# A change to a kernel

A Trainium2 kernel in raw Bass for eight cores. Each change is traced through the code before it is run; then its result is given, and at the end why.

## The inputs

From the reference program:

~~~python
D_MODEL = 1024
BATCH = 8
SEQ = 4096
DEPTH = 2
EPS = 1e-6
N_BRANCH = 4
BRANCH_WIDTH = D_MODEL // 2
GRID_W = 64
FNET_GROUPS = 4
FNET_GROUP_DIM = BRANCH_WIDTH // FNET_GROUPS
NAT_HEADS = 8
NAT_HEAD_DIM = BRANCH_WIDTH // NAT_HEADS
WIN_ROWS = 8
WIN_COLS = 16
CONV_WIDTH = 31
CONV_PAD = CONV_WIDTH // 2
CHUNK = 128
SGU_GROUPS = 4
SGU_GROUP_DIM = BRANCH_WIDTH // SGU_GROUPS
W_ = BRANCH_WIDTH
IN_SPLITS = (W_, 4 * W_, 6 * W_, 8 * W_, 12 * W_)
IN_COLS = 12 * W_ + N_BRANCH * D_MODEL
def setup_inputs(seed: int = 0) -> dict:
    key = jax.random.key(seed)
    ks = jax.random.split(key, 16)
    f32 = jnp.float32
    L, D, W = DEPTH, D_MODEL, BRANCH_WIDTH
    return {
        "x": jax.random.normal(ks[0], (BATCH, SEQ, D), f32),
        "norm_g": 1.0 + 0.02 * jax.random.normal(ks[1], (L, D), f32),
        "w_in": jax.random.normal(ks[2], (L, D, IN_COLS), f32) * D ** -0.5,
        "nat_rpb": 0.02 * jax.random.normal(ks[3], (L, NAT_HEADS, 2 * WIN_ROWS - 1, 2 * WIN_COLS - 1), f32),
        "conv_w": jax.random.normal(ks[4], (L, CONV_WIDTH, W), f32) * CONV_WIDTH ** -0.5,
        "conv_b": 0.01 * jax.random.normal(ks[5], (L, W), f32),
        "conv_ln_g": 1.0 + 0.02 * jax.random.normal(ks[6], (L, W), f32),
        "conv_ln_b": 0.01 * jax.random.normal(ks[7], (L, W), f32),
        "sgu_ln_g": 1.0 + 0.02 * jax.random.normal(ks[8], (L, W), f32),
        "sgu_ln_b": 0.01 * jax.random.normal(ks[9], (L, W), f32),
        "sgu_w": jax.random.normal(ks[10], (L, SGU_GROUPS, CHUNK, CHUNK), f32) * CHUNK ** -0.5,
        "sgu_b": 1.0 + 0.02 * jax.random.normal(ks[11], (L, SGU_GROUPS, CHUNK), f32),
        "w_branch": jax.random.normal(ks[12], (L, N_BRANCH, W, D), f32) * W ** -0.5,
        "w_out": jax.random.normal(ks[13], (L, D, D), f32) * D ** -0.5,
        "final_g": 1.0 + 0.02 * jax.random.normal(ks[14], (D,), f32),
    }
~~~

## The kernel

This version passes the check below. Parts that the changes do not touch are left out, as marked.

~~~python
import contextlib
import numpy as np
import ml_dtypes
import concourse.bass as bass
import concourse.mybir as mybir
from concourse.bass_utils import run_bass_kernel_spmd
F32 = mybir.dt.float32
BF16 = mybir.dt.bfloat16
AF = mybir.ActivationFunctionType
ALU = mybir.AluOpType
NPBF = ml_dtypes.bfloat16
T = 4096
D = 1024
W = 512
L = 2
EPS = 1e-6
def host_consts():
    c = {}
    c["ident"] = np.eye(128, dtype=np.float32).astype(NPBF)
# ... lines 20 to 22 left out
    c["cs128"] = np.concatenate([np.cos(ang) * s128, np.sin(ang) * s128], axis=1).astype(NPBF)
    t1 = np.arange(64)
    phi = 2 * np.pi * np.outer(t1, t1) / 64.0
    C, S = np.cos(phi) / 8.0, np.sin(phi) / 8.0
    f1 = np.zeros((128, 128), np.float64)
    f1[0:64, 0:64] = C
    f1[64:128, 0:64] = -S
    f1[0:64, 64:128] = S
    f1[64:128, 64:128] = C
    c["f1"] = f1.astype(NPBF)
# ... lines 33 to 36 left out
    dft = np.concatenate([np.cos(th) / 8.0, -np.sin(th) / 8.0], axis=0)
    c["dft"] = dft.reshape(128, 4096).astype(NPBF)
    c["ones512"] = np.full((128, 128), 1.0 / 512.0, np.float32).astype(NPBF)
    stk = np.zeros((128, 32), np.float32)
    stk[np.arange(128), np.arange(128) % 32] = 1
    c["stack32"] = stk
    c["neghalf"] = np.full((128, 4), -0.5, np.float32)
    return c
def conv_taps(w):
    w = np.concatenate([w, np.zeros((L, 1, W), np.float32)], axis=1)
# ... lines 47 to 54 left out
        for at, r0, k_row0, nrow in ((0, 24, 20, 16), (512, 0, 0, 12), (896, 56, 52, 12)):
# ... lines 56 to 71 left out
    def tick(self, name, key, by=1):
        self.n[name] = self.n.get(name, 0) + by
        self.count[name, key] = self.n[name]
        return by
# ... lines 76 to 79 left out
    def at(self, name, key):
        return 1 if self.first is None else self.first.count[name, key]
# ... lines 82 to 87 left out
def write(book):
# ... lines 89 to 91 left out
    x_in = din("x", [T, D])
    ng_in = din("norm_g_bc", [L, 128, D])
    fg_in = din("final_g_bc", [128, D])
    win_in = din("w_in", [L, D, 10240])
    wbr_in = din("w_branch", [L, 4 * W, D])
    wout_in = din("w_out", [L, D, D])
# ... lines 98 to 103 left out
    c_ident = din("c_ident", [128, 128], BF16)
    c_cs128 = din("c_cs128", [128, 256], BF16)
    c_f1 = din("c_f1", [128, 128], BF16)
    c_dft = din("c_dft", [128, 4096], BF16)
    c_ones512 = din("c_ones512", [128, 128], BF16)
    c_neghalf = din("c_neghalf", [128, 4])
    c_stack32 = din("c_stack32", [128, 32])
    out_t = nc.dram_tensor("out", [T, D], F32, kind="ExternalOutput")
# ... lines 112 to 120 left out
    thm_d = scratch("thm", [4 * D, T])
    ys_d = scratch("ys", [4 * W, T])
    x1_d = scratch("x1", [T, D], F32)
    stack = contextlib.ExitStack()
    NBF = 103 * 1024
    SB = stack.enter_context(nc.sbuf_tensor("sb", [128, NBF], BF16))
    SBF = SB.bitcast(F32)
    PSH = [stack.enter_context(nc.psum_tensor("ps%d" % i, [128, 512], F32)) for i in range(8)]
    PS = [p[:] for p in PSH]
    PSB = [p.bitcast(BF16)[:] for p in PSH]
    class Arena:
        def __init__(self, base=0):
            self.off = base
        def bf(self, n):
            o = self.off
            self.off += (n + 31) // 32 * 32
            assert self.off <= NBF, self.off
            return SB[:, o:o + n]
        def f32(self, n):
            o = self.off
            self.off += (2 * n + 31) // 32 * 32
            assert self.off <= NBF, self.off
            return SBF[:, o // 2:o // 2 + n]
    A0 = Arena()
    ident = A0.bf(128)
    cs128 = A0.bf(256)
    f1 = A0.bf(128)
    ones512 = A0.bf(128)
    neghalf = A0.f32(4)
    eps_t = A0.f32(1)
    dft = A0.bf(4096)
    dftv = dft.rearrange("p (a b) -> p a b", b=64)
    BASE = A0.off
    TOP0 = NBF - (16 * D + 8 * D + 32 * 512)
    TOPW = NBF - 16 * D
    _AT = Arena(TOP0)
# ... lines 157 to 163 stand in the diff
    aT = A1.bf(4 * T).rearrange("p (g t) -> p g t", g=4)
    wbuf = [A1.bf(8 * 512).rearrange("p (k c) -> p k c", k=8) for _ in range(2)]
    SH = A1.off
    g_bc = A1.f32(D)
    xt = [A1.f32(D) for _ in range(8)]
    sqj = [A1.bf(D) for _ in range(4)]
    hb = [A1.bf(D) for _ in range(8)]
    ms = [A1.f32(4) for _ in range(2)]
    rstd = [A1.f32(4) for _ in range(2)]
    A3 = Arena(SH)
    stage = [A3.bf(T) for _ in range(2)]
    thb_ = [A3.bf(512) for _ in range(2)]
    vst = [A3.bf(512) for _ in range(4)]
    vsts_ = [A3.f32(6) for _ in range(4)]
    vmv = [A3.f32(2) for _ in range(4)]
    vve = [A3.f32(1) for _ in range(4)]
    rs3s = [A3.f32(1) for _ in range(4)]
    SH3 = A3.off
    A2 = Arena(A3.off)
    Qs = A2.bf(64 * 128)
    Ass = [A2.bf(128 * 64) for _ in range(2)]
    XW = 540
    A5 = Arena(NBF - 22112)
    X4s = [A5.bf(16 * XW).rearrange("p (g t) -> p g t", g=16) for _ in range(2)]
    taps = A5.bf(128 * 32).rearrange("p (j c) -> p j c", c=32)
    cws = A5.f32(128)
    stack32 = A5.f32(32)
    cv = [A5.f32(3) for _ in range(4)]
    hg = [A5.f32(1) for _ in range(4)]
    hbv = [A5.f32(1) for _ in range(4)]
# ... lines 194 to 236 left out
    def by_tile(out, src):
        return (out.rearrange("p (c r w) -> p r c w", c=4, r=8), src.rearrange("p (r c w) -> p r c w", c=4, r=8))
# ... lines 239 to 247 left out
    xt7 = [A7.f32(D) for _ in range(4)]
    sq7s = [A7.f32(D) for _ in range(2)]
    ms7s = [A7.f32(1) for _ in range(2)]
    rs7s = [A7.f32(1) for _ in range(2)]
    fg_bc = A7.f32(D)
# ... lines 253 to 259 left out
    S = Sems()
    tick, frees, at = book.tick, book.frees, book.at
    PHASES = 5
    xsrc = [x_in, x1_d]
# ... lines 264 to 300 left out
    def stage1_blocks(grp):
        return ([grp - 1] if grp >= 1 else []) + ([7] if grp == 7 else [])
    def evac_by(kind, idx, g, blk):
        return "dve" if blk % 2 == 0 else "act"
    with nc.Block() as block:
        @block.tensor
        def _(e):
            holder = [None] * 8
            turn = [0]
            side = [0]
            def bank(key, b=None, of=8):
                if b is None:
                    b = turn[0] % of
                    turn[0] = (b + 1) % of
                if holder[b] is not None:
                    name, v = book.freed(holder[b])
                    if name:
                        e.wait_ge(S[name], v)
                holder[b] = key
                book.put_bank(key, b)
                return b
            def side_bank(key):
                side[0] = (side[0] + 1) % 4
                return bank(key, 4 + side[0])
            def phase_end(p):
                e.drain().then_inc(S["phase_over"], 1)
                e.wait_ge(S["phase_over"], 5 * (p + 1))
            def zrows(l, idx, i):
                b = bank(("z", l, idx, 0, i), of=4)
                for k in range(8):
                    ins = e.matmul(PS[b], lhsT=hT[:, k, i * 128:(i + 1) * 128], rhs=wbuf[POS[idx] % 2][:, k, :],
                                   start=(k == 0), stop=(k == 7))
                ins.then_inc(S["projected"], tick("projected", (l, idx, 0, i)))
            def zgroup(l, idx, g, blk, of=4):
                b = bank(("z", l, idx, g, blk), of=of)
                wv, c0 = wbuf[POS[idx] % 2], g * 128
                if idx in (4, 5):
                    wv, c0 = wbuf[POS[4 + g // 2] % 2], (idx - 4) * 256 + g % 2 * 128
                for k in range(8):
# ... lines 340 to 346 stand in the diff
                e.wait_ge(S["weights_loaded0"], at("weights_loaded0", (l, 0)))
                for grp in range(8):
                    for i in range(grp * 4, grp * 4 + 4):
                        b = bank(("tr", l, i), 4 + i % 4)
                        e.wait_ge(S["h_scaled"], at("h_scaled", (l, i)))
                        for c in range(8):
                            ins = e.transpose(out=PSB[b][:, c * 128:(c + 1) * 128],
                                              in_=hb[i % 8][:, c * 128:(c + 1) * 128], identity=ident)
                        ins.then_inc(S["h_turned"], tick("h_turned", (l, i)))
                    for blk in stage1_blocks(grp):
                        e.wait_ge(S["hT_by_act"], at("hT_by_act", (l, 4 * blk + 2)))
                        e.wait_ge(S["hT_by_dve"], at("hT_by_dve", (l, 4 * blk + 3)))
                        for g in range(4):
                            zgroup(l, 0, g, blk, 4)
                phase_end(P0)
                def inputs():
                    for g in range(4):
                        if g % 2 == 0:
                            wn = "weights_loaded%d" % (POS[4 + g // 2] % 2)
                            e.wait_ge(S[wn], at(wn, (l, 4 + g // 2)))
                        for blk in range(8):
                            for idx in (4, 5):
                                zgroup(l, idx, g, blk)
                                yield
                    e.wait_ge(S["weights_loaded%d" % (POS[6] % 2)], at("weights_loaded%d" % (POS[6] % 2), (l, 6)))
                    for n in range(32):
                        zgroup(l, 6, n // 8, n % 8)
                        yield
                    e.wait_ge(S["weights_loaded%d" % (POS[7] % 2)], at("weights_loaded%d" % (POS[7] % 2), (l, 7)))
                    for i in range(32):
                        zrows(l, 7, i)
                        yield
                def fourier():
                    for g in range(4):
                        Qv = Qs.rearrange("p (t m) -> p t m", m=128)
                        Av = Ass[g % 2].rearrange("p (m k) -> p m k", k=64)
                        for tb in range(16):
                            b = side_bank(("f", l, g, tb))
                            for j in range(4):
                                lh = aT[:, g, tb * 4 + j:T:64]
                                e.matmul(PS[b][0:64, j * 128:(j + 1) * 128], lhsT=lh, rhs=cs128[:, 0:128], start=True, stop=True)
                                ins = e.matmul(PS[b][64:128, j * 128:(j + 1) * 128], lhsT=lh, rhs=cs128[:, 128:256],
                                               start=True, stop=True)
                            ins.then_inc(S["fourier_step"], tick("fourier_step", (l, g, tb)))
                            yield
                        e.wait_ge(S["fourier_by_dve"], at("fourier_by_dve", (l, g, 14)))
                        e.wait_ge(S["fourier_by_act"], at("fourier_by_act", (l, g, 15)))
                        for mb in range(16):
                            b = side_bank(("f", l, g, 16 + mb))
                            for j in range(8):
                                lh = Qv[:, :, mb * 8 + j]
                                e.matmul(PS[b][0:64, j * 64:(j + 1) * 64], lhsT=lh, rhs=f1[:, 0:64], start=True, stop=True)
                                ins = e.matmul(PS[b][64:128, j * 64:(j + 1) * 64], lhsT=lh, rhs=f1[:, 64:128], start=True, stop=True)
                            ins.then_inc(S["fourier_step"], tick("fourier_step", (l, g, 16 + mb)))
                            yield
                        e.wait_ge(S["fourier_by_dve"], at("fourier_by_dve", (l, g, 30)))
                        e.wait_ge(S["fourier_by_act"], at("fourier_by_act", (l, g, 31)))
                        for kb in range(8):
                            b = side_bank(("f", l, g, 32 + kb))
                            for j in range(8):
                                k1 = kb * 8 + j
                                ins = e.matmul(PS[b][:, j * 64:(j + 1) * 64], lhsT=Av[:, :, k1], rhs=dftv[:, k1, :],
                                               start=True, stop=True)
# ... lines 410 to 415 stand in the diff
                for kind, idx in CHUNKS:
                    wn = "weights_loaded%d" % (POS[idx] % 2)
                    e.wait_ge(S[wn], at(wn, (l, idx)))
                    for g in range(4):
                        for blk in range(8):
                            zgroup(l, idx, g, blk)
                phase_end(P0 + 1)
                def proj():
                    for idx in (11, 1, 2, 3, 9):
                        wn = "weights_loaded%d" % (POS[idx] % 2)
                        e.wait_ge(S[wn], at(wn, (l, idx)))
                        for n in range(32):
                            if idx == 3:
                                zrows(l, idx, n)
                            else:
                                zgroup(l, idx, n // 8, n % 8, 4)
                            yield
                def conv():
                    e.wait_ge(S["taps_built"], at("taps_built", l))
                    for blk in range(10):
                        for g in range(4):
                            if g == 0 and 1 <= blk <= 8:
                                e.wait_ge(S["conv_out"], at("conv_out", (l, blk - 1, 3)))
                                b = side_bank(("mean", l, blk - 1))
                                for c in range(4):
                                    ins = e.matmul(PS[b], lhsT=ones512, rhs=cxbs[(blk - 1) % 2][:, c, :], start=(c == 0), stop=(c == 3))
                                ins.then_inc(S["conv_mean_sum"], tick("conv_mean_sum", (l, blk - 1)))
                            if g == 1 and 1 <= blk <= 8:
                                e.wait_ge(S["conv_squared"], at("conv_squared", (l, blk - 1)))
                                b = side_bank(("sq", l, blk - 1))
                                for c in range(4):
                                    ins = e.matmul(PS[b], lhsT=ones512, rhs=sqb[:, c, :], start=(c == 0), stop=(c == 3))
                                ins.then_inc(S["conv_square_sum"], tick("conv_square_sum", (l, blk - 1)))
                            if blk < 8:
                                xn = "conv_x_loaded%d" % (blk % 2)
                                e.wait_ge(S[xn], at(xn, (l, blk, 3)))
# ... lines 452 to 490 left out
                def attention():
                    for s in range(131):
                        if s < 128:
# ... lines 494 to 513 left out
                            for h in range(2):
                                e.matmul(PS[4 + h][:, 0:nk], lhsT=ident, rhs=tab[:, 3 * h + KIND[c], at0:at0 + nk], start=False,
                                         stop=True).then_inc(S["scores"], tick("scores", (l, s, h)))
                        if 2 <= s < 130:
# ... lines 518 to 521 left out
                            for h in range(2):
                                for k in range(len(key_groups(j))):
                                    ins = e.transpose(out=PSB[b][:, (4 * h + k) * 128:(4 * h + k + 1) * 128],
                                                      in_=Ps[u % 3][h][:, k * 128:(k + 1) * 128], identity=ident)
# ... lines 526 to 547 left out
                    next(parts[part], None)
                phase_end(P0 + 3)
                turn[0] = 0
                e.wait_ge(S["merge_weights_loaded"], 16 * 2 * (l + 1))
                def outproj(blk):
                    mT = mTs[blk % 2]
                    e.wait_ge(S["merged"], at("merged", (l, blk, 7)))
                    for tt in range(4):
                        for hf in range(2):
                            b = bank(("o", l, blk, tt, hf))
                            for kd in range(8):
                                ins = e.matmul(PS[b], lhsT=mT[:, kd, tt * 128:(tt + 1) * 128],
                                               rhs=wo[:, kd, hf * 512:(hf + 1) * 512], start=(kd == 0), stop=(kd == 7))
                            ins.then_inc(S["out_projected"], tick("out_projected", (l, blk, tt, hf)))
                for blk in range(8):
                    ysb = ysbs[blk % 2]
                    e.wait_ge(S["ys_loaded%d" % (blk % 2)], at("ys_loaded%d" % (blk % 2), (l, blk, 1)))
                    for dg in range(8):
                        for n in range(4):
                            b = bank(("p", l, blk, dg, n))
                            for kc in range(4):
                                ins = e.matmul(PS[b], lhsT=wbr[:, n * 4 + kc, dg * 128:(dg + 1) * 128],
                                               rhs=ysb[:, n * 4 + kc, :], start=(kc == 0), stop=(kc == 3))
                            ins.then_inc(S["branch_projected"], tick("branch_projected", (l, blk, dg, n)))
                        if dg == 3 and blk > 0:
                            outproj(blk - 1)
                outproj(7)
                phase_end(P0 + 4)
        @block.scalar
        def _(e):
# ... lines 578 to 588 stand in the diff
                            e.wait_ge(S["mean_square"], at("mean_square", (l, grp - 2)))
                        if i >= 4:
# ... lines 591 to 596 stand in the diff
                        e.activation(out=hT[:, :, i * 128:(i + 1) * 128],
                                     in_=PSB[b][:, 0:1024].rearrange("p (k t) -> p k t", k=8), func=AF.Copy).then_inc(
                            S["hT_by_act"], frees("hT_by_act", (l, i), ("tr", l, i)))
                    for blk in stage1_blocks(grp):
                        for g in range(4):
                            if (g + blk) % 2 == 0:
                                e.wait_ge(S["projected"], at("projected", (l, 0, g, blk)))
                                e.activation(out=aT[:, g, bs512(blk)], in_=PS[book.bank(("z", l, 0, g, blk))],
                                             func=AF.Copy).then_inc(
                                    S["a_by_act"], frees("a_by_act", (l, g, blk), ("z", l, 0, g, blk)))
                phase_end(P0)
                def inputs():
                    for t in range(32):
                        yield
                        key = ("z", l, 5, t // 8, t % 8)
                        if t >= 2:
                            e.wait_ge(S["tanh_used"], at("tanh_used", (l, t - 2)))
                        e.wait_ge(S["projected"], at("projected", key[1:]))
                        e.activation(out=thb_[t % 2], in_=PS[book.bank(key)], func=AF.Tanh, scale=0.5).then_inc(
                            S["tanh_done"], frees("tanh_done", (l, t), key))
                        yield
                    for n in range(32):
                        g, blk = n // 8, n % 8
                        sb_ = stage_slot(6, g)
                        if blk == 0:
                            e.wait_ge(S["stage_stored%d" % sb_], at("stage_stored%d" % sb_, stage_prev(l, 6, g)))
                        if blk % 2 == 1:
                            key = ("z", l, 6, g, blk)
                            e.wait_ge(S["projected"], at("projected", key[1:]))
                            e.activation(out=stage[sb_][:, bs512(blk)], in_=PS[book.bank(key)], func=AF.Copy).then_inc(
                                S["stage_by_act"], frees("stage_by_act", key[1:], key))
                        yield
                def fourier():
                    for g in range(4):
                        As = Ass[g % 2]
                        for st in range(40):
                            if st % 2 == 1:
                                e.wait_ge(S["fourier_step"], at("fourier_step", (l, g, st)))
                                src = PS[book.bank(("f", l, g, st))]
# ... lines 636 to 639 left out
                                else:
                                    out = aT[:, g, :].rearrange("p (k2 k1) -> p k1 k2", k1=64)[:, (st - 32) * 8:(st - 31) * 8, :]
                                    src = src.rearrange("p (j k2) -> p j k2", k2=64)
                                e.activation(out=out, in_=src, func=AF.Copy).then_inc(
# ... lines 644 to 648 left out
                for kind, idx in CHUNKS:
                    for n in range(32):
# ... lines 651 to 654 left out
                        e.activation(out=thb_[t % 2], in_=PS[book.bank(key)], func=AF.Tanh, scale=0.5).then_inc(
                            S["tanh_done"], tick("tanh_done", (l, t)))
                phase_end(P0 + 1)
                def gate(idx, t0):
                    for n in range(32):
# ... lines 660 to 663 left out
                        e.activation(out=thb_[t % 2], in_=PS[book.bank(key)], func=AF.Tanh, scale=0.5).then_inc(
                            S["tanh_done"], tick("tanh_done", (l, t)))
                        yield
                def proj():
                    yield from gate(11, 96)
                    for idx in (1, 2):
                        for n in range(32):
# ... lines 671 to 674 left out
                            if blk % 2 == 1:
                                key = ("z", l, idx, g, blk)
                                e.wait_ge(S["projected"], at("projected", key[1:]))
                                out, src = stage[sb_][:, bs512(blk)], PS[book.bank(key)]
                                if idx == 1:
                                    out, src = by_tile(out, src)
                                e.activation(out=out, in_=src, func=AF.Copy, scale=(0.125 if idx == 1 else 1.0)).then_inc(
# ... lines 682 to 692 left out
                def conv():
                    e.wait_ge(S["conv_gains"], at("conv_gains", (l, 3)))
                    for blk in range(10):
                        for s in range(4):
                            if blk < 8:
# ... lines 698 to 702 left out
                                e.activation(out=cxbs[blk % 2][:, s, :], in_=PS[book.bank(("c", l, blk, s))], func=AF.Identity,
                                             scale=0.5, bias=cv[s][:, 0:1]).then_inc(
                                    S["conv_out"], frees("conv_out", (l, blk, s), ("c", l, blk, s)))
                            if s == 2 and 1 <= blk <= 8:
# ... lines 707 to 712 left out
                                e.activation(out=rstd5, in_=var5, func=AF.Exp, scale=-0.5).then_inc(
                                    S["conv_rstd"], tick("conv_rstd", (l, blk - 1)))
                            if s < 2 and blk >= 2:
                                for g in (2 * s, 2 * s + 1):
# ... lines 717 to 719 left out
                                    e.activation(out=th5s[g], in_=t5s[g], func=AF.Tanh, scale=hg[g], bias=hbv[g])
                                    e.activation(out=y5s[g], in_=t5s[g], func=AF.Identity, scale=hg[g], bias=hbv[g]).then_inc(
# ... lines 722 to 728 left out
                def logits():
                    for n in range(256):
# ... lines 731 to 736 left out
                        e.activation(out=stage[sb_][:, bs512(blk)], in_=PS[book.bank(key)], func=AF.Tanh, scale=0.5).then_inc(
# ... lines 738 to 763 left out
                        e.dma_start(out=ysbs[blk % 2][:, hf * 8:(hf + 1) * 8, :],
                                    in_=ys_d.ap()[hf * 1024:(hf + 1) * 1024, bs512(blk)].rearrange("(j p) t -> p j t", p=128)
                                    ).then_inc(S[ysn], tick(ysn, (l, blk, hf), 16))
                def outproj(blk):
                    for tt in range(4):
                        i = blk * 4 + tt
                        b2 = i % 2
                        if l == L - 1:
                            e.wait_ge(S["out_tile"], at("out_tile", (l, i, 1)))
                            if i >= 2:
                                e.wait_ge(S["out_mean_square"], at("out_mean_square", i - 2))
                            e.activation(out=sq7s[b2], in_=xt7[i % 4], func=AF.Square).then_inc(
                                S["out_squared"], tick("out_squared", i))
                            e.wait_ge(S["out_normed"], at("out_normed", i))
                        else:
                            e.wait_ge(S["out_tile"], at("out_tile", (l, i, 1)))
                        on = "out_stored%d" % (i % 4)
                        e.dma_start(out=xdst[l].ap()[i * 128:(i + 1) * 128, :], in_=xt7[i % 4]).then_inc(
                            S[on], tick(on, (l, i), 16))
                load_ys(0)
                for blk in range(8):
                    if blk + 1 < 8:
                        load_ys(blk + 1)
                    if blk > 0:
                        outproj(blk - 1)
                outproj(7)
                phase_end(P0 + 4)
        @block.vector
        def _(e):
            def phase_end(p):
                e.drain().then_inc(S["phase_over"], 1)
# ... lines 795 to 812 stand in the diff
                                      in_=PSB[4 + i % 4][:, 0:1024].rearrange("p (k t) -> p k t", k=8)).then_inc(
                            S["hT_by_dve"], frees("hT_by_dve", (l, i), ("tr", l, i)))
                    for blk in stage1_blocks(grp):
                        for g in range(4):
                            if (g + blk) % 2 == 1:
                                e.wait_ge(S["projected"], at("projected", (l, 0, g, blk)))
                                e.tensor_copy(out=aT[:, g, bs512(blk)], in_=PS[book.bank(("z", l, 0, g, blk))]).then_inc(
                                    S["a_by_dve"], frees("a_by_dve", (l, g, blk), ("z", l, 0, g, blk)))
                phase_end(P0)
                def inputs():
                    for t in range(32):
                        yield
                        g, blk = t // 8, t % 8
                        sb_ = stage_slot(4, g)
                        prev = stage_prev(l, 4, g)
                        if blk == 0 and prev:
                            e.wait_ge(S["stage_stored%d" % sb_], at("stage_stored%d" % sb_, prev))
                        key = ("z", l, 4, g, blk)
                        e.wait_ge(S["projected"], at("projected", key[1:]))
                        e.wait_ge(S["tanh_done"], at("tanh_done", (l, t)))
                        e.scalar_tensor_tensor(out=stage[sb_][:, bs512(blk)], in0=thb_[t % 2], scalar=1.0,
                                               in1=PS[book.bank(key)], op0=ALU.add, op1=ALU.mult).then_inc(
                            S["tanh_used"], frees("tanh_used", (l, t), key))
                        yield
                    for n in range(32):
                        g, blk = n // 8, n % 8
                        sb_ = stage_slot(6, g)
                        if blk == 0:
                            e.wait_ge(S["stage_stored%d" % sb_], at("stage_stored%d" % sb_, stage_prev(l, 6, g)))
                        if blk % 2 == 0:
# ... lines 843 to 867 left out
                def fourier():
                    for g in range(4):
                        As = Ass[g % 2]
                        for st in range(40):
                            if st % 2 == 0:
                                e.wait_ge(S["fourier_step"], at("fourier_step", (l, g, st)))
                                src = PS[book.bank(("f", l, g, st))]
# ... lines 875 to 878 left out
                                else:
                                    out = aT[:, g, :].rearrange("p (k2 k1) -> p k1 k2", k1=64)[:, (st - 32) * 8:(st - 31) * 8, :]
                                    src = src.rearrange("p (j k2) -> p j k2", k2=64)
                                e.tensor_copy(out=out, in_=src).then_inc(
# ... lines 883 to 917 left out
                def proj():
                    yield from gate(11, 96)
                    for idx in (1, 2):
                        for n in range(32):
# ... lines 922 to 925 left out
                            if blk % 2 == 0:
                                key = ("z", l, idx, g, blk)
                                e.wait_ge(S["projected"], at("projected", key[1:]))
                                out, src = stage[sb_][:, bs512(blk)], PS[book.bank(key)]
                                if idx == 1:
                                    out, src = by_tile(out, src)
                                e.tensor_scalar(out=out, in0=src, scalar1=(0.125 if idx == 1 else 1.0), scalar2=None,
# ... lines 933 to 1064 left out
                def outproj(blk):
                    for tt in range(4):
# ... lines 1067 to 1077 left out
                        if l == L - 1:
                            e.wait_ge(S["out_squared"], at("out_squared", i))
                            e.tensor_scalar(out=sq7s[b2], in0=sq7s[b2], scalar1=1.0 / D, scalar2=EPS, op0=ALU.mult, op1=ALU.add,
# ... lines 1081 to 1097 left out
                            pc += 1
                        e.wait_ge(S["branch_gated"], at("branch_gated", (l, pc - 1)))
                        e.tensor_tensor(out=tn[2], in0=tn[2], in1=tn[3], op=ALU.add).then_inc(
                            S["pair_sum"], tick("pair_sum", (l, blk, dg, 1)))
                        e.tensor_tensor(out=tn[0], in0=tn[0], in1=tn[1], op=ALU.add).then_inc(
                            S["pair_sum"], tick("pair_sum", (l, blk, dg, 0)))
                        if dg == 0 and blk >= 2:
                            e.wait_ge(S["out_projected"], at("out_projected", (l, blk - 2, 3, 1)))
                        e.wait_ge(S["pair_sum"], at("pair_sum", (l, blk, dg, 0)))
                        e.tensor_tensor(out=mT[:, dg, :], in0=tn[0], in1=tn[2], op=ALU.add).then_inc(
                            S["merged"], tick("merged", (l, blk, dg)))
                        if dg == 3 and blk > 0:
                            outproj(blk - 1)
                outproj(7)
                phase_end(P0 + 4)
        @block.gpsimd
        def _(e):
            def phase_end(p):
                e.drain().then_inc(S["phase_over"], 1)
                e.wait_ge(S["phase_over"], 5 * (p + 1))
            def load_w(l, idx):
                wn = "weights_loaded%d" % (POS[idx] % 2)
                if idx in (4, 5):
                    for half in range(2):
                        c0 = W_COLS[4 + half] + (idx - 4) * 256
                        e.dma_start(out=wbuf[POS[idx] % 2][:, :, half * 256:half * 256 + 256],
                                    in_=win_in.ap()[l][:, c0:c0 + 256].rearrange("(k p) c -> p k c", p=128)).then_inc(
                            S[wn], tick(wn, (l, idx), 16))
                    return
                e.dma_start(out=wbuf[POS[idx] % 2], in_=win_in.ap()[l][:, W_COLS[idx]:W_COLS[idx] + 512].rearrange(
# ... lines 1128 to 1138 stand in the diff
                        e.wait_ge(S["h_scaled"], at("h_scaled", (l, 4 * grp - 5)))
                    e.tensor_scalar(out=rstd[grp % 2], in0=ms[grp % 2], scalar1=1.0 / D, scalar2=EPS, op0=ALU.mult,
                                    op1=ALU.add).then_inc(S["mean_square"], tick("mean_square", (l, grp)))
                    e.wait_ge(S["mean_square"], at("mean_square", (l, grp)))
                    e.tensor_tensor(out=rstd[grp % 2], in0=rstd[grp % 2], in1=neghalf, op=ALU.pow).then_inc(
                        S["rstd"], tick("rstd", (l, grp)))
                phase_end(P0)
                load_w(l, 5)
                e.wait_ge(S["projected"], at("projected", (l, 5, 1, 7)))
                load_w(l, 6)
                e.wait_ge(S["projected"], at("projected", (l, 5, 3, 7)))
                load_w(l, 7)
                e.wait_ge(S["projected"], at("projected", (l, 6, 3, 7)))
                load_w(l, 8)
                for i in range(32):
                    e.wait_ge(S["v_moments"], at("v_moments", (l, i)))
                    e.tensor_scalar(out=vve[i % 4], in0=vmv[i % 4][:, 1:2], scalar1=EPS, scalar2=None, op0=ALU.add).then_inc(
                        S["v_eps"], tick("v_eps", (l, i)))
                    e.wait_ge(S["v_eps"], at("v_eps", (l, i)))
                    if i >= 4:
                        e.wait_ge(S["v_done"], at("v_done", (l, i - 4)))
                    e.tensor_tensor(out=rs3s[i % 4], in0=vve[i % 4], in1=neghalf[:, 0:1], op=ALU.pow).then_inc(
                        S["v_rstd"], tick("v_rstd", (l, i)))
                e.wait_ge(S["projected"], at("projected", chunk_end(l, 7)))
                load_w(l, 10)
                e.wait_ge(S["projected"], at("projected", chunk_end(l, 8)))
                load_w(l, 11)
                phase_end(P0 + 1)
                def proj():
                    for n in range(160):
# ... lines 1169 to 1208 left out
                def logits():
                    for n in range(256):
# ... lines 1211 to 1214 left out
                        if n == 80:
                            e.dma_start(out=wbr, in_=wbr_in.ap()[l].rearrange("(j p) d -> p j d", p=128)).then_inc(
# ... lines 1217 to 1227 left out
                                    S["probs_normed"], tick("probs_normed", (l, u, h)))
                        if s < 128:
                            hp, j, c = TILES[s]
                            if c == 1 and (hp, j) != (0, 0):
                                if j == 1 and hp < 3:
                                    e.wait_ge(S["scores"], at("scores", (l, hp * 32 + 3, 1)))
                                    load_table(hp + 1, 1)
                                elif j == 7 and hp < 3:
                                    e.wait_ge(S["scores"], at("scores", (l, hp * 32 + 27, 1)))
                                    load_table(hp + 1, 0)
                                elif j == 0:
                                    e.wait_ge(S["scores"], at("scores", (l, hp * 32 - 1, 1)))
                                    load_table(hp, 2)
                        yield
                for part in (1, 0, 2):
                    load_table(0, part)
                parts = {"logits": logits(), "attention": attention()}
                for part in MIX2:
                    next(parts[part], None)
                phase_end(P0 + 3)
                e.dma_start(out=wo, in_=wout_in.ap()[l].rearrange("(j p) d -> p j d", p=128)).then_inc(
                    S["merge_weights_loaded"], 16)
                if l == L - 1:
                    for i in range(32):
                        e.wait_ge(S["out_mean_square"], at("out_mean_square", i))
                        e.tensor_tensor(out=rs7s[i % 2], in0=ms7s[i % 2], in1=neghalf[:, 0:1], op=ALU.pow).then_inc(
                            S["out_rstd"], tick("out_rstd", i))
                phase_end(P0 + 4)
        @block.sync
        def _(e):
# ... lines 1258 to 1279 stand in the diff
                    if blk >= 2:
                        e.wait_ge(S["conv_sum"], at("conv_sum", (l, blk - 2, 3)))
                    for sh in range(4):
                        c0 = 16 + blk * 512 + sh - 15
                        e.dma_start(out=X4s[blk % 2][32 * sh:32 * sh + 32, :, :],
                                    in_=hc_d.ap()[:, c0:c0 + XW].rearrange("(g c) t -> c g t", c=32)).then_inc(
                            S[xn], tick(xn, (l, blk, sh), 16))
                for g in range(4):
                    e.wait_ge(S["tanh_used"], at("tanh_used", (l, 8 * g + 7)))
                    sn = "stage_stored%d" % stage_slot(4, g)
                    e.dma_start(out=hc_d.ap()[g * 128:(g + 1) * 128, 16:16 + T], in_=stage[stage_slot(4, g)]).then_inc(
                        S[sn], tick(sn, (l, 4, g), 16))
                for g in range(4):
                    e.wait_ge(S["stage_by_dve"], at("stage_by_dve", (l, 6, g, 6)))
                    e.wait_ge(S["stage_by_act"], at("stage_by_act", (l, 6, g, 7)))
                    sn = "stage_stored%d" % stage_slot(6, g)
                    e.dma_start(out=uT_d.ap()[g * 128:(g + 1) * 128, :], in_=stage[stage_slot(6, g)]).then_inc(
                        S[sn], tick(sn, (l, 6, g), 16))
                for i in range(32):
                    vn_ = "v_stored%d" % (i % 4)
                    e.wait_ge(S["v_done"], at("v_done", (l, i)))
                    e.dma_start(out=vn_d.ap()[i * 128:(i + 1) * 128, :], in_=vst[i % 4]).then_inc(
                        S[vn_], tick(vn_, (l, 7, i), 16))
                for kind, idx in CHUNKS:
                    dst, row0 = DST[idx]
                    if idx == 10:
                        for g in range(4):
                            sn = "stage_stored%d" % stage_slot(4, g)
                            e.wait_ge(S[sn], at(sn, (l, 4, g)))
                        e.dma_start(out=cws, in_=convw_in.ap()[l]).then_inc(S["conv_loaded"], 16)
# ... lines 1310 to 1434 left out
                def load_v(hp, qd):
                    vn_ = "v_loaded%d" % qd
                    src = vtok_d.ap()[qd * 1024:(qd + 1) * 1024, hp * 128:(hp + 1) * 128].rearrange(
                        "(r a w) d -> a w r d", r=4, a=4)
                    for c in range(4):
                        for a in range(4):
                            e.dma_start(out=vw[32 * a:32 * a + 32, 4 * qd:4 * qd + 4, c, :],
                                        in_=src[a, KEY_COL[c]:KEY_COL[c] + 32]).then_inc(S[vn_], tick(vn_, (l, hp, qd, c), 16))
# ... lines 1443 to 1516 left out
                def load_x(i):
                    b4 = i % 4
                    xn = "x7_loaded%d" % b4
                    if i >= 4:
                        e.wait_ge(S["out_stored%d" % b4], at("out_stored%d" % b4, (l, i - 4)))
                    e.dma_start(out=xt7[b4], in_=xsrc[l].ap()[i * 128:(i + 1) * 128, :]).then_inc(S[xn], tick(xn, (l, i), 16))
# ... lines 1523 to 1546 left out
def make_in_maps(inputs):
# ... lines 1548 to 1554 left out
    shared = {
        "norm_g_bc": bc(f(inputs["norm_g"])),
        "final_g_bc": np.ascontiguousarray(np.broadcast_to(f(inputs["final_g"])[None, :], (128, D))),
        "w_in": f(inputs["w_in"]),
        "w_branch": f(inputs["w_branch"]).reshape(L, 4 * W, D),
# ... lines 1560 to 1568 left out
        "c_ident": c["ident"], "c_cs128": c["cs128"], "c_f1": c["f1"], "c_dft": c["dft"],
        "c_ones512": c["ones512"], "c_neghalf": c["neghalf"], "c_stack32": c["stack32"],
# ... lines 1571 to 1581 left out
~~~

## The check

Each version is built for the chip and then run in the instruction-level simulator with its race detector on. The run must end, and the outputs must be finite and agree with the reference within bounds. A version can fail by a data race, a semaphore race, a deadlock, NaN or inf, wrong values, a read of memory that it has not written, or a refusal by the build. The simulator fills memory that was never written with NaN and refuses most reads of bytes that still belong to an earlier tile.

## Change 1, to the kernel above

~~~diff
--- before.py
+++ after.py
@@ -157,7 +157,7 @@
     thm0 = _AT.bf(32 * 512).rearrange("p (j t) -> p j t", j=32)
     wo = _AT.bf(8 * D).rearrange("p (j d) -> p j d", j=8)
     wbr = _AT.bf(16 * D).rearrange("p (j d) -> p j d", j=16)
-    zeros = wbr[:, 0, 0:64]
+    zeros = wbr[:, 15, D - 64:D]
     A1 = Arena(BASE)
     hT = A1.bf(8 * T).rearrange("p (k t) -> p k t", k=8)
     AT0 = A1.off
@@ -340,7 +340,7 @@
                     ins = e.matmul(PS[b], lhsT=wv[:, k, c0:c0 + 128],
                                    rhs=hT[:, k, bs512(blk)], start=(k == 0), stop=(k == 7))
                 ins.then_inc(S["projected"], tick("projected", (l, idx, g, blk)))
-            e.wait_ge(S["const_loaded"], 16 * 6)
+            e.wait_ge(S["const_loaded"], 16 * 2)
             for l in range(L):
                 P0 = l * PHASES
                 turn[0] = 0
@@ -410,6 +410,7 @@
                             ins.then_inc(S["fourier_step"], tick("fourier_step", (l, g, 32 + kb)))
                             yield
                 turn[0] = 0
+                e.wait_ge(S["tables_loaded"], 16 * 4)
                 parts = {"inputs": inputs(), "fourier": fourier()}
                 for part in FRONT:
                     next(parts[part], None)
@@ -578,11 +579,11 @@
             def phase_end(p):
                 e.drain().then_inc(S["phase_over"], 1)
                 e.wait_ge(S["phase_over"], 5 * (p + 1))
-            e.wait_ge(S["const_loaded"], 16 * 6)
+            e.wait_ge(S["const_loaded"], 16 * 2)
             e.wait_ge(S["eps_set"], 1)
             for l in range(L):
                 P0 = l * PHASES
-                for grp in range(8):
+                def squares(grp):
                     for i in range(grp * 4, grp * 4 + 4):
                         e.wait_ge(S["x_loaded%d" % (i % 8)], at("x_loaded%d" % (i % 8), (l, i)))
                         if i % 4 == 0 and grp >= 2:
@@ -591,6 +592,10 @@
                             e.wait_ge(S["x_squared"], at("x_squared", (l, i - 4)))
                         e.activation(out=sqj[i % 4], in_=xt[i % 8], func=AF.Square,
                                      accum_out=ms[grp % 2][:, i % 4:i % 4 + 1]).then_inc(S["x_squared"], tick("x_squared", (l, i)))
+                squares(0)
+                for grp in range(8):
+                    if grp < 7:
+                        squares(grp + 1)
                     for i in (grp * 4, grp * 4 + 2):
                         b = 4 + i % 4
                         e.wait_ge(S["h_turned"], at("h_turned", (l, i)))
@@ -795,18 +800,21 @@
                 e.wait_ge(S["phase_over"], 5 * (p + 1))
             e.memset(zeros, 0.0).then_inc(S["zeros_set"], 1)
             e.memset(eps_t, EPS).then_inc(S["eps_set"], 1)
-            e.wait_ge(S["const_loaded"], 16 * 6)
+            e.wait_ge(S["const_loaded"], 16 * 2)
             for l in range(L):
                 P0 = l * PHASES
                 e.wait_ge(S["norm_gain_loaded"], 16 * (l + 1))
-                for grp in range(8):
-                    tiles = range(grp * 4, grp * 4 + 4)
+                def scale(grp):
                     e.wait_ge(S["rstd"], at("rstd", (l, grp)))
-                    for i in tiles:
+                    for i in range(grp * 4, grp * 4 + 4):
                         if i >= 8:
                             e.wait_ge(S["h_turned"], at("h_turned", (l, i - 8)))
                         e.scalar_tensor_tensor(out=hb[i % 8], in0=xt[i % 8], scalar=rstd[grp % 2][:, i % 4:i % 4 + 1], in1=g_bc,
                                                op0=ALU.mult, op1=ALU.mult).then_inc(S["h_scaled"], tick("h_scaled", (l, i)))
+                scale(0)
+                for grp in range(8):
+                    if grp < 7:
+                        scale(grp + 1)
                     for i in (grp * 4 + 1, grp * 4 + 3):
                         e.wait_ge(S["h_turned"], at("h_turned", (l, i)))
                         e.tensor_copy(out=hT[:, :, i * 128:(i + 1) * 128],
@@ -1128,11 +1136,12 @@
                     "(k p) c -> p k c", p=128)).then_inc(S[wn], tick(wn, (l, idx), 16))
             def chunk_end(l, idx):
                 return (l, idx, 0, 31) if idx in (3, 7) else (l, idx, 3, 7)
-            e.wait_ge(S["const_loaded"], 16 * 6)
             for l in range(L):
                 P0 = l * PHASES
                 load_w(l, 0)
                 load_w(l, 4)
+                if l == 0:
+                    e.wait_ge(S["const_loaded"], 16 * 2)
                 for grp in range(8):
                     e.wait_ge(S["x_squared"], at("x_squared", (l, 4 * grp + 3)))
                     if grp >= 2:
@@ -1258,22 +1267,32 @@
             def phase_end(p):
                 e.drain().then_inc(S["phase_over"], 1)
                 e.wait_ge(S["phase_over"], 5 * (p + 1))
-            for ap, src in ((ident, c_ident), (cs128, c_cs128), (f1, c_f1),
-                            (ones512, c_ones512), (neghalf, c_neghalf), (dft, c_dft)):
+            def load_xn(l, i):
+                xn = "x_loaded%d" % (i % 8)
+                if i >= 8:
+                    e.wait_ge(S["h_scaled"], at("h_scaled", (l, i - 8)))
+                e.dma_start(out=xt[i % 8], in_=xsrc[l].ap()[i * 128:(i + 1) * 128, :]).then_inc(S[xn], tick(xn, (l, i), 16))
+            for i in range(4):
+                load_xn(0, i)
+            for ap, src in ((ident, c_ident), (neghalf, c_neghalf)):
                 e.dma_start(out=ap, in_=src.ap()).then_inc(S["const_loaded"], 16)
+            e.dma_start(out=g_bc, in_=ng_in.ap()[0]).then_inc(S["norm_gain_loaded"], 16)
+            for i in range(4, 8):
+                load_xn(0, i)
+            for ap, src in ((cs128, c_cs128), (f1, c_f1), (ones512, c_ones512), (dft, c_dft)):
+                e.dma_start(out=ap, in_=src.ap()).then_inc(S["tables_loaded"], 16)
             e.wait_ge(S["zeros_set"], 1)
             for g in range(4):
                 for c0, n in ((0, 16), (16 + T, 48)):
                     e.dma_start(out=hc_d.ap()[g * 128:(g + 1) * 128, c0:c0 + n], in_=zeros[:, 0:n]).then_inc(S["pad_stored"], 16)
-            e.wait_ge(S["pad_stored"], 16 * 8)
             for l in range(L):
                 P0 = l * PHASES
-                e.dma_start(out=g_bc, in_=ng_in.ap()[l]).then_inc(S["norm_gain_loaded"], 16)
-                for i in range(32):
-                    xn = "x_loaded%d" % (i % 8)
-                    if i >= 8:
-                        e.wait_ge(S["h_scaled"], at("h_scaled", (l, i - 8)))
-                    e.dma_start(out=xt[i % 8], in_=xsrc[l].ap()[i * 128:(i + 1) * 128, :]).then_inc(S[xn], tick(xn, (l, i), 16))
+                if l > 0:
+                    e.dma_start(out=g_bc, in_=ng_in.ap()[l]).then_inc(S["norm_gain_loaded"], 16)
+                for i in range(8 if l == 0 else 0, 32):
+                    load_xn(l, i)
+                if l == 0:
+                    e.wait_ge(S["pad_stored"], 16 * 8)
                 phase_end(P0)
                 def load_conv(blk):
                     xn = "conv_x_loaded%d" % (blk % 2)
~~~

### Trace

1. The hunks, in order.
 - `zeros` moves from `wbr[:, 0, 0:64]` to `wbr[:, 15, D - 64:D]`.
 - PE waits `const_loaded` for 32 instead of 96, and waits the new `tables_loaded` for 64 before `inputs`/`fourier`.
 - ACT splits its squares into `squares(grp)` and runs them one group ahead of the `hT` evacuation (`xt`, `sqj`, `ms`, banks 4 and 6).
 - DVE splits its scaling into `scale(grp)`, also one group ahead (`hb`, `xt`, `rstd`, banks 5 and 7).
 - GpSimd issues `load_w(l, 0)` and `load_w(l, 4)` before its constants wait, which is now 32 and in layer 0 only.
 - SP issues x tiles 0 to 3, two constants, `g_bc`, x tiles 4 to 7, four tables, then the pads. The `pad_stored` wait moves behind the x loads of layer 0.

2. Address of `zeros`. NBF = 105472 elements, and `wbr` is the last allocation of `_AT`, at 89088 to 105472. The new `zeros` is therefore 105408 to 105472. BASE = 128 + 256 + 128 + 128 + 32 + 32 + 4096 = 4800. A1 then runs: `hT` to 37568, `aT` to 53952, `wbuf` to 62144, `g_bc` to 64192, `xt` to 80576, `sqj` to 84672, `hb` to 92864, `ms` and `rstd` to 92992. The old place, 89088, lay inside `hb[4]` (88768 to 89792), which explains the old early pad wait. The new place is clear of every A1 buffer, so phase 0 may run while pad DMAs still read it. The operand is a [128, 64] slice of one row, legal for the memset and for `zeros[:, 0:n]` with n of 16 and 48.

3. Does anything else write 105408 and up before the pads are read? A5 starts at NBF - 22112, and its printed parts total 17280 + 4096 + 256 + 64 + 384 = 22080, so `hbv[3]` is 105408 to 105440 and does overlap. Its printed use, like `cws` and `X4s`, comes after phase 0. SP runs `e.wait_ge(S["pad_stored"], 16 * 8)` before `phase_end(P0)` when l is 0, and every engine waits there for 5 drains. All eight pad DMAs have thus landed before any engine enters phase 1. The `wbr` load is later still. The same wait puts the `hc_d` pads in DRAM before `load_conv` reads them.

4. Pad source: DVE's `e.memset(zeros, 0.0).then_inc(S["zeros_set"], 1)` precedes all its waits, and SP waits for 1 before issuing the pads. The read is ordered and cannot deadlock.

5. Constants. `const_loaded` receives exactly two DMAs, 32, for `ident` and `neghalf`. The Trainium skill says only the full count means that data has landed; a wait for the total of both is sound although they share a semaphore. Phase 0 reads `ident` on PE after the wait and `neghalf` on GpSimd after its own wait, which precedes `op=ALU.pow`. `tables_loaded` receives four DMAs, 64, covering `cs128`, `f1`, `ones512` and `dft`. Printed readers are all PE: `fourier()` and the mean and square sums in `conv()`. The generators run their bodies only at `next`, after `e.wait_ge(S["tables_loaded"], 16 * 4)`. In layer 1 the wait is already met, and nothing increments it again. The class `Sems` is left out; `S = Sems()` takes no list of names, and no printed line declares a name, so whether a name is made at its first use cannot be seen directly.

6. `g_bc`: layer 0's load gives 16, met by DVE's `16 * (l + 1)`; layer 1's load is issued after the previous phase end and gives 32. Only one increment is possible before each wait. The destination, 62144 to 64192, has no earlier user in layer 0.

7. x loads. Ticks for `x_loaded0` to `7` stay in ascending i: 0 to 7 before the loop, then `range(8, 32)` in layer 0 and `range(0, 32)` in layer 1. Tile 8 reuses `xt[0]` after `h_scaled(0)`. ACT also reads `xt[0]`; is that covered? `scale` waits `rstd(0)`, made after `mean_square(0)`, made after `x_squared(3)`. So both reads precede `h_scaled(0)`, and each semaphore has one DMA in flight.

8. ACT and DVE order, first trips. ACT: squares 0, squares 1, evacuate 0, squares 2, evacuate 1 and z block 0. DVE: scale 0, scale 1, evacuate 0, scale 2, evacuate 1 and z block 0.
 - Squares 0 and 1 need x tiles 0 to 7, issued without waits. GpSimd then makes `rstd` 0 and 1 in distinct slots.
 - Scale 0 and 1 need no `h_turned`, because i < 8. PE turns 0 to 3 into banks 4 to 7, which both engines evacuate.
 - Squares 2 needs x tiles 8 to 11, hence `h_scaled` 0 to 3, done; and `mean_square(0)`, which protects `ms[0]`.
 - Scale 2 needs `rstd(2)` and `h_turned` 0 to 3. Neither needs evacuation 1.

9. Could running ahead close a cycle in the middle, say scale 5 in trip 4? It needs `h_turned` 12 to 15, which PE makes in its group 3 using banks freed by evacuation 2, both in earlier trips. It needs `rstd(5)`, hence squares 5, the start of ACT's trip 4. ACT reaches that after trip 3: evacuation 3 and z block 2. PE's z block 2 follows its group 3 transposes and waits `hT_by_act(10)` and `hT_by_dve(11)`, evacuation 2. Its banks 0 to 3 come from z block 1, freed in trip 2. GpSimd's group 5 waits `h_scaled(15)`, that is scale 3, issued in trip 2. All edges point to earlier trips.

10. Last trip. In trip 7 nothing is squared or scaled ahead. Both engines evacuate group 7 first, then blocks 6 and 7, the order in which PE produces them; PE's block 7 wants `hT_by_act(30)` and `hT_by_dve(31)`, both already issued ahead of the block evacuations. No cycle there.

11. Buffer reuse with the lead. `hb[i % 8]` has eight slots and scale waits `h_turned(i - 8)`; group grp + 1 only overwrites group grp - 1. `rstd[grp % 2]` is rewritten after `h_scaled(4 * grp - 5)`, the last tile of group grp - 2. `sqj[i % 4]` waits `x_squared(i - 4)`. Two-slot buffers suffice because the lead is one group. PSUM banks and their release counters keep their per-engine order.

12. GpSimd. Weight loads ahead of the constants touch only `wbuf`; each has its own wait on PE, and layer 1 issues them after a phase end as before. The `pow` remains guarded by the layer 0 wait, which persists into layer 1.

13. Weighing. No fault was found. The riskiest access is the pad DMAs' read of `zeros` while phase 0 runs; it closes by the address 105408 against A1's end 92992, and by the `pad_stored` wait before `phase_end(P0)`. The next is the one-group lead, which closes because every wait points to an earlier trip. The remaining doubt is the unseen semaphore class and the arenas left out. The forecast is that the version passes.

Verdict before the run: it passes the check (chance of passing: 92 in 100).

### Result

The version passed the check. It also gave the right result on a Trainium2 chip.

## Why change 1 passed

A near version failed with a data race:

~~~text
RaceCondition: Single-core race (core 0)
WRITE(sb) without proper synchronization with prior op READ(sb) that updates pad_stored to 112, but this WRITE only waited on pad_stored >= 0. The prior op is SDMA packets on HWDGE queue of SP (qSPDynamicHW) engines 0,1,2,3,4,5,6,7,8,9,10,11,12,13,14,15 (#21 on engine 0).
Prior Instruction I-44909 :  SP DMACopy out=[dt.bfloat16@hc_set+1597440:[[4160, 128], [1, 16]]] in=[dt.bfloat16@sb_set+89088:[[105472, 128], [1, 16]]] queue=qSPDynamicHW mode=Copy oob_is_err=True cce_op=AluOpType.bypass single_packet=False ant_dge_precooked=True  update:S[pad_stored]+=16
[cut]
~~~

From that version to this one:

~~~diff
--- before.py
+++ after.py
@@ -158,5 +158,5 @@
     wo = _AT.bf(8 * D).rearrange("p (j d) -> p j d", j=8)
     wbr = _AT.bf(16 * D).rearrange("p (j d) -> p j d", j=16)
-    zeros = wbr[:, 0, 0:64]
+    zeros = wbr[:, 15, D - 64:D]
     A1 = Arena(BASE)
     hT = A1.bf(8 * T).rearrange("p (k t) -> p k t", k=8)
~~~

The easiest place to break was the lifetime of `zeros`. The change moves the wait `e.wait_ge(S["pad_stored"], 16 * 8)` from before the x loads to just before `phase_end(P0)`, so the pad DMAs may still be reading `zeros` while phase 0 computes.

At its old place `zeros` was `wbr[:, 0, 0:64]`, elements 89088 to 89152 of `sb`. From the printed allocations `hb[4]` covers 88768 to 89792, so DVE's `scalar_tensor_tensor` into `hb[4]` overwrites those bytes, and nothing in `scale` waits on `pad_stored`.

The message shows that pairing: a pad DMA reading `sb_set+89088` and a later write that "only waited on pad_stored >= 0". The writer's name is cut, but the DVE scale into `hb[4]` is the only printed write to those bytes after the memset and before `phase_end(P0)`, and whatever comes after that follows the pad wait.

`zeros = wbr[:, 15, D - 64:D]` is 105408 to 105472, past the end of `rstd` at 92992, so no phase 0 buffer overlaps it. Later owners, `hbv[3]` and `wbr`, come after `phase_end(P0)`, which SP joins only after the pads are stored. The old kernel could keep 89088 because its wait preceded the x loads that every scale needs.

The rule, that a compute engine's write must wait for an earlier DMA's read of the same bytes, comes from the message; the addresses come from the code.

The trace in hindsight. The forecast was right. Steps 2 and 3 decided it: they placed the old `zeros` inside `hb[4]`, the new one past 92992, and the pad wait before `phase_end(P0)`. Recounted, 105408, 92992, 88768 to 89792 and the A5 total 22080 hold. No step's conclusion is false, but "All edges point to earlier trips" in step 9, repeated in step 13 as "every wait points to an earlier trip", says too much. In trip 4 `scale(5)` waits, through `rstd(5)`, on `squares(5)` of ACT's own trip 4, and each evacuation waits on transposes of its own group. No cycle follows, because `squares(5)` opens ACT's trip and needs only work of earlier trips. Steps 8 to 11 also hold for the one-group lead. The result settles step 5's doubt whether `tables_loaded` exists in the unseen `Sems`. Step 13 left unseen arenas open; the pass shows no race there on the simulated run.

To carry over. When a wait on a DMA that reads a scratch slice is moved later, compute the slice's address range and check every buffer overlaid on it that may now be written before the wait.
